# A change to a kernel

A Trainium2 kernel in Tile. Each change is traced through the code before it is run; then its result is given, and at the end why.

## The inputs

From the reference program:

~~~python
D_MODEL = 1024
BATCH = 1
SEQ = 512
DEPTH = 1
POOL_WINDOWS = (2, 4, 8, 16)
N_POOL_GROUPS = len(POOL_WINDOWS)
POOL_WIDTH = D_MODEL // 2
POOL_GROUP = POOL_WIDTH // N_POOL_GROUPS
N_HEADS = 4
HEAD_DIM = D_MODEL // 16
V_HEAD_DIM = 2 * HEAD_DIM
QK_WIDTH = N_HEADS * 2 * HEAD_DIM
ATTN_WIDTH = N_HEADS * V_HEAD_DIM
Q_BLOCK = 128
OFF_POOL = 0
OFF_Q = OFF_POOL + POOL_WIDTH
OFF_K = OFF_Q + QK_WIDTH
OFF_V = OFF_K + QK_WIDTH
OFF_GP = OFF_V + ATTN_WIDTH
OFF_GA = OFF_GP + D_MODEL
IN_WIDTH = OFF_GA + D_MODEL
N_GROUPS = 4
EXPERTS_PER_GROUP = 8
N_EXPERTS = N_GROUPS * EXPERTS_PER_GROUP
TOP_K = 2
D_EXPERT = D_MODEL // 2
ROW_BLOCK = 512
EPS = 1e-6
kernel_name = "hybrid_pool_diffattn_hmoe_block"
_drawn_inputs = setup_inputs
def setup_inputs(seed: int = 0) -> dict:
    key = jax.random.key(seed)
    ks = jax.random.split(key, 24)
    f32 = jnp.float32
    nrm = lambda k, shape, fan: jax.random.normal(k, shape, f32) * (fan ** -0.5)
    gain = lambda k, shape: 1.0 + 0.02 * jax.random.normal(k, shape, f32)
    L = DEPTH
    return {
        "x": jax.random.normal(ks[0], (BATCH, SEQ, D_MODEL), f32),
        "norm1_g": gain(ks[1], (L, D_MODEL)),
        "w_in": nrm(ks[2], (L, D_MODEL, IN_WIDTH), D_MODEL),
        "pool_w": nrm(ks[3], (L, N_POOL_GROUPS, POOL_GROUP, POOL_GROUP), POOL_GROUP),
        "pool_scale": gain(ks[4], (L, POOL_WIDTH)),
        "w_pool_up": nrm(ks[5], (L, POOL_WIDTH, D_MODEL), POOL_WIDTH),
        "q_norm_g": gain(ks[6], (L, HEAD_DIM)),
        "k_norm_g": gain(ks[7], (L, HEAD_DIM)),
        "lambda_q1": 0.1 * jax.random.normal(ks[8], (L, HEAD_DIM), f32),
        "lambda_k1": 0.1 * jax.random.normal(ks[9], (L, HEAD_DIM), f32),
        "lambda_q2": 0.1 * jax.random.normal(ks[10], (L, HEAD_DIM), f32),
        "lambda_k2": 0.1 * jax.random.normal(ks[11], (L, HEAD_DIM), f32),
        "subln_g": gain(ks[12], (L, V_HEAD_DIM)),
        "w_attn_up": nrm(ks[13], (L, ATTN_WIDTH, D_MODEL), ATTN_WIDTH),
        "w_out": nrm(ks[14], (L, D_MODEL, D_MODEL), D_MODEL),
        "norm2_g": gain(ks[15], (L, D_MODEL)),
        "w_router_group": nrm(ks[16], (L, D_MODEL, N_GROUPS), D_MODEL),
        "b_router_group": 0.01 * jax.random.normal(ks[17], (L, N_GROUPS), f32),
        "w_router_expert": nrm(ks[18], (L, D_MODEL, N_EXPERTS), D_MODEL),
        "b_router_expert": 0.01 * jax.random.normal(ks[19], (L, N_EXPERTS), f32),
        "w_expert_gate": nrm(ks[20], (L, N_EXPERTS, D_MODEL, D_EXPERT), D_MODEL),
        "w_expert_up": nrm(ks[21], (L, N_EXPERTS, D_MODEL, D_EXPERT), D_MODEL),
        "w_expert_down": nrm(ks[22], (L, N_EXPERTS, D_EXPERT, D_MODEL), D_EXPERT),
    }
def setup_inputs(seed=0):
    import zlib
    import numpy as np
    out = dict(_drawn_inputs(seed))
    spreads = {}
    factors = {'pool_scale': 11.037,
     'q_norm_g': 3.502,
     'k_norm_g': 5.683,
     'lambda_k1': 8.0,
     'lambda_q2': 8.0,
     'subln_g': 11.306,
     'b_router_group': 20.548,
     'b_router_expert': 16.386,
     'norm2_g': 4.089}
    for name, (base, spread) in spreads.items():
        noise = np.random.default_rng([zlib.crc32(name.encode()), seed]).standard_normal(out[name].shape)
        drawn = base * np.exp(spread * noise) if base else spread * noise
        out[name] = __import__('jax').numpy.asarray(drawn.astype(out[name].dtype))
    for name, factor in factors.items():
        out[name] = (out[name] * factor).astype(out[name].dtype)
    return out
~~~

## The kernel

This version passes the check below. Parts that the changes do not touch are left out, as marked.

~~~python
import math
from contextlib import ExitStack
import concourse.bass as bass
import concourse.tile as tile
from concourse import mybir
from concourse.bass import ds
from concourse._compat import with_exitstack
F32 = mybir.dt.float32
F32R = mybir.dt.float32r
BF16 = mybir.dt.bfloat16
I32 = mybir.dt.int32
AF = mybir.ActivationFunctionType
OP = mybir.AluOpType
AX = mybir.AxisListType
ET = mybir.EngineType
SEQ, D = 512, 1024
NT, ND = SEQ // 128, D // 128
H, HD = 4, 64
POOL_W = (2, 4, 8, 16)
OFF_POOL, OFF_Q, OFF_K, OFF_V, OFF_GP, OFF_GA = 0, 512, 1024, 1536, 2048, 3072
NG, EPG, NE = 4, 8, 32
DE = 512
CAP = 64
NOV = 16
EPS = 1e-6
LAM_INIT = 0.8 - 0.6 * math.exp(-0.3 * 0)
NEG = -1.0e30
NBIG = 21
NSM = 9
@with_exitstack
def hybrid_block_kernel(
    ctx: ExitStack,
    tc: tile.TileContext,
    x: bass.AP,
    norm1_g: bass.AP,
    w_in: bass.AP,
    pool_w: bass.AP,
    pool_scale: bass.AP,
    w_pool_up: bass.AP,
# ... lines 40 to 57 left out
):
# ... lines 59 to 61 left out
    w_in, w_pool_up, w_attn_up, w_out = w_in[0], w_pool_up[0], w_attn_up[0], w_out[0]
    w_gate, w_up, w_down = w_gate[0], w_up[0], w_down[0]
    const = ctx.enter_context(tc.tile_pool(name="const", bufs=1))
    tiny = ctx.enter_context(tc.tile_pool(name="tiny", bufs=3))
    big = ctx.enter_context(tc.tile_pool(name="big", bufs=NBIG))
    sm = ctx.enter_context(tc.tile_pool(name="sm", bufs=NSM))
    psum = ctx.enter_context(tc.tile_pool(name="psum", bufs=8, space=bass.MemoryType.PSUM))
    ctx.enter_context(tc.manual_schedule())
    names = iter(range(10 ** 6))
    def S(shape, dt=F32, name="s"):
        return big.tile(shape, dt, tag="S", name=f"{name}{next(names)}")
    def T(name="t"):
        return sm.tile([128, 528], F32, tag="T", name=f"{name}{next(names)}")
    def bank(name="b", shape=(128, 512)):
        return psum.tile(list(shape), F32, tag="B", name=f"{name}{next(names)}")
    def small(shape, tag, dt=F32, bufs=3):
        return tiny.tile(shape, dt, tag=tag, name=f"{tag}{next(names)}", bufs=bufs)
    mm = nc.tensor.matmul
    tt = nc.vector.tensor_tensor
    ts = nc.vector.tensor_scalar
    stt = nc.vector.scalar_tensor_tensor
    def f(ap):
        return ap.bitcast(F32)
    xt = [S([128, 2, D], name="x") for _ in range(2)]
    def x_tile(t):
        return xt[t // 2][:, t % 2, :]
    def load_x(t):
        nc.sync.dma_start(x_tile(t), x_rows[t * 128:(t + 1) * 128, :])
    def bcast(ap, n):
        return bass.AP(tensor=ap.tensor, offset=ap.offset, ap=[[0, 128], [1, n]])
    def load_piece(w, k0, c0):
        st = S([128, 4, 512], name="w")
        nc.sync.dma_start(st, w[k0 * 128:(k0 + 4) * 128, c0:c0 + 512].rearrange("(k p) c -> p k c", p=128))
        return st
    def split_piece(st):
        hi = S([128, 4, 512], F32R, name="wh")
        nc.scalar.copy(hi, st)
        lo = S([128, 4, 512], F32R, name="wl")
        tt(lo, st, f(hi), op=OP.subtract)
        return hi, lo
    pieces = []
    for c0 in (OFF_Q, OFF_K, OFF_V, OFF_POOL, OFF_GP, OFF_GP + 512, OFF_GA):
        pieces += [(w_in, 0, c0), (w_in, 4, c0)]
    pieces += [(w_pool_up, 0, 0), (w_pool_up, 0, 512), (w_attn_up, 0, 0)]
    pieces += [(w_in, 0, OFF_GA + 512), (w_in, 4, OFF_GA + 512), (w_attn_up, 0, 512)]
    pieces += [(w_out, 0, 0), (w_out, 4, 0), (w_out, 0, 512), (w_out, 4, 512)]
    staged, ready = {}, {}
    n_loaded = [0]
    def stage_next():
        i = n_loaded[0]
        if i < len(pieces):
            staged[i] = load_piece(*pieces[i])
            n_loaded[0] += 1
    def make_ready(i):
        if i < len(pieces) and i not in ready:
            ready[i] = split_piece(staged.pop(i))
    for t in range(NT):
        load_x(t)
        if t == 0:
            g1 = S([128, 2, D], name="g1")[:, 0, :]
            nc.sync.dma_start(g1, bcast(norm1_g, D))
    stage_next()
    stage_next()
    jp = const.tile([128, 128], F32, name="jp")
    nc.gpsimd.iota(jp, pattern=[[1, 128]], base=0, channel_multiplier=-1, allow_small_or_imprecise_dtypes=True)
    ident = const.tile([128, 128], F32, name="ident")
    ts(ident, jp, 0.0, None, op0=OP.is_equal)
    mhalf = const.tile([128, 8], F32, name="mhalf")
    nc.gpsimd.memset(mhalf, -0.5)
    def rsqrt(r, ms):
        nc.gpsimd.tensor_tensor(r, ms, mhalf[:, :ms.shape[-1]], op=OP.pow)
    qk_g = const.tile([128, 2], F32, name="qk_g")
    lam_v = const.tile([128, 4, HD], F32, name="lam_v")
    cols = const.tile([128, 8], F32, name="cols")
    wgrp = S([128, 4, 4, 128], name="wgrp")
    wr = const.tile([128, ND, NG + NE], F32, name="wr")
    br = const.tile([128, NG + NE], F32, name="br")
    def load_consts():
        for i, g in enumerate((q_norm_g, k_norm_g)):
            for m in range(2):
                nc.gpsimd.dma_start(qk_g[m * 64:(m + 1) * 64, i:i + 1],
                                    bass.AP(tensor=g.tensor, offset=g.offset, ap=[[1, 64], [1, 1]]))
        for i, v in enumerate((lambda_q1, lambda_k1, lambda_q2, lambda_k2)):
            nc.gpsimd.dma_start(lam_v[:, i, :], bcast(v, HD))
        nc.gpsimd.dma_start(cols[:, 0:4], bass.AP(tensor=pool_scale.tensor, offset=pool_scale.offset,
                                                  ap=[[1, 128], [128, 4]]))
        nc.gpsimd.dma_start(cols[:, 4:5], bass.AP(tensor=subln_g.tensor, offset=subln_g.offset,
                                                  ap=[[1, 128], [1, 1]]))
        nc.gpsimd.dma_start(wgrp[:, 0], pool_w[0].rearrange("g c d -> c g d"))
        nc.gpsimd.dma_start(wr[:, :, :NG], w_rg[0].rearrange("(p j) n -> p j n", j=ND))
        nc.gpsimd.dma_start(wr[:, :, NG:], w_re[0].rearrange("(p j) n -> p j n", j=ND))
        nc.gpsimd.dma_start(br[:, :NG], bcast(b_rg, NG))
        nc.gpsimd.dma_start(br[:, NG:], bcast(b_re, NE))
    load_consts()
    bias4 = S([128, H, SEQ], name="bias")
    rc = const.tile([128, 16], F32, name="rc")
    neglam = const.tile([128, 1], F32, name="neglam")
    def late_consts():
        dist = T("dist")
        nc.gpsimd.iota(dist[:, :SEQ], pattern=[[-1, SEQ]], base=SEQ - 128, channel_multiplier=1,
                       allow_small_or_imprecise_dtypes=True)
        for h in range(H):
            nc.gpsimd.tensor_scalar(bias4[:, h, :], dist[:, :SEQ], -(2.0 ** (-8.0 * (h + 1) / H)), None, op0=OP.mult)
            nc.gpsimd.affine_select(bias4[:, h, :], bias4[:, h, :], pattern=[[-1, SEQ]], base=SEQ - 128,
                                    channel_multiplier=1, compare_op=OP.is_ge, fill=NEG)
        nc.gpsimd.iota(rc, pattern=[[1, 16]], base=1, channel_multiplier=0, allow_small_or_imprecise_dtypes=True)
        nc.vector.reciprocal(rc, rc)
        ts(qk_g[:, 0:1], qk_g[:, 0:1], HD ** -0.5, None, op0=OP.mult)
        ts(cols[:, 4:5], cols[:, 4:5], 1.0 - LAM_INIT, None, op0=OP.mult)
        lsum = const.tile([128, 2], F32, name="lsum")
        lscr = const.tile([128, HD], F32, name="lscr")
        for i in range(2):
            stt(lscr, lam_v[:, 2 * i, :], 1.0, lam_v[:, 2 * i + 1, :], op0=OP.mult, op1=OP.mult,
                accum_out=lsum[:, i:i + 1])
        nc.scalar.activation(lsum, lsum, AF.Exp)
        stt(neglam, lsum[:, 1:2], -LAM_INIT, lsum[:, 0:1], op0=OP.add, op1=OP.subtract)
    hT = [(S([128, 4, SEQ], F32R, name="hTh"), S([128, 4, SEQ], F32R, name="hTl")) for _ in range(2)]
    rst = const.tile([128, NT], F32, name="rst")
    def h_norm(t):
        xn = S([128, 2, D], name="xn")
        ss = small([128, 1], "ss")
        nc.scalar.activation(xn[:, 1, :], x_tile(t), AF.Square, accum_out=ss)
        ms = small([128, 1], "ms")
        ts(ms, ss, 1.0 / D, EPS, op0=OP.mult, op1=OP.add)
        rsqrt(rst[:, t:t + 1], ms)
        stt(xn[:, 0, :], x_tile(t), rst[:, t:t + 1], g1, op0=OP.mult, op1=OP.mult)
        return xn
    def h_transpose(t, xn):
        for half in range(2):
            p = bank("tx", (128, 4, 128))
            for j in range(4):
                c = half * 4 + j
                nc.tensor.transpose(p[:, j, :], xn[:, 0, c * 128:(c + 1) * 128], ident)
            hi, lo = hT[half]
            s = slice(t * 128, (t + 1) * 128)
            nc.scalar.copy(hi[:, :, s], p)
            tt(lo[:, :, s], p, f(hi[:, :, s]), op=OP.subtract)
    def tok_unit(b, i, kh, t, src, first, last):
        whi, wlo = ready[i]
        ahi, alo = src[kh]
        s = slice(t * 128, (t + 1) * 128)
        for k in range(4):
            mm(b, ahi[:, k, s], whi[:, k, :], start=first and k == 0, stop=False)
            mm(b, ahi[:, k, s], wlo[:, k, :], start=False, stop=False)
            mm(b, alo[:, k, s], whi[:, k, :], start=False, stop=last and k == 3)
    def ch_unit(b, i, blk, src, first, last):
        whi, wlo = ready[i]
        ahi, alo = src
        s = slice(blk * 128, (blk + 1) * 128)
        for k in range(4):
            mm(b, whi[:, k, s], ahi[:, k, :], start=first and k == 0, stop=False)
            mm(b, whi[:, k, s], alo[:, k, :], start=False, stop=False)
            mm(b, wlo[:, k, s], ahi[:, k, :], start=False, stop=last and k == 3)
    qT = S([128, H, SEQ], name="qT")
    kT = S([128, H, SEQ], name="kT")
    vv = S([128, NT, SEQ], name="v")
    def qk_norm(b):
        qs = T("qs")
        sq = T("sq")
        nc.scalar.activation(sq[:, :512], b, AF.Square)
        nc.scalar.copy(qs[:, :512], b)
        ms = small([128, 8], "ms8")
        nc.vector.tensor_reduce(ms, sq[:, :512].rearrange("p (a b) -> p a b", b=HD), axis=AX.X, op=OP.add)
        ts(ms, ms, 1.0 / HD, EPS, op0=OP.mult, op1=OP.add)
        r = small([128, 8], "r8")
        rsqrt(r, ms)
        q3 = qs[:, :512].rearrange("p (a b) -> p a b", b=HD)
        tt(q3, q3, r[:, :, None].to_broadcast([128, 8, HD]), op=OP.mult)
        return qs
    def qk_transpose(qs, which, t):
        p = bank("tq", (128, 4, 128))
        for h in range(H):
            nc.tensor.transpose(p[:, h, :], qs[:, h * 128:(h + 1) * 128], ident)
        dst = (qT, kT)[which]
        nc.scalar.mul(dst[:, :, t * 128:(t + 1) * 128], p, qk_g[:, which:which + 1])
    oT = (S([128, H, SEQ], F32R, name="oTh"), S([128, H, SEQ], F32R, name="oTl"))
    def attention():
        st = {}
        def scores(c):
# ... lines 241 to 330 left out
    def pool_group(g, b):
        w = POOL_W[g]
        PAD = 16
        u = T("u")
        nc.gpsimd.memset(u[:, :PAD], 0.0)
        nc.scalar.copy(u[:, PAD:], b)
        s = u
        k = 1
        while k < w:
            n = T("us")
            nc.gpsimd.memset(n[:, :PAD], 0.0)
            nc.gpsimd.tensor_tensor(n[:, PAD:], s[:, PAD:], s[:, PAD - k:PAD + SEQ - k], op=OP.add)
            s = n
            k *= 2
        d = T("ud")
        stt(d[:, w:SEQ], s[:, PAD + w:], 1.0 / w, u[:, PAD + w:], op0=OP.mult, op1=OP.subtract)
        tt(d[:, :w], s[:, PAD:PAD + w], rc[:, :w], op=OP.mult)
        tt(d[:, :w], d[:, :w], u[:, PAD:PAD + w], op=OP.subtract)
        yield
        p = bank("y")
        mm(p, wgrp[:, 0, g, :], d[:, :SEQ], start=True, stop=True)
        nc.scalar.mul(yT[0][:, g, :], p, cols[:, g:g + 1])
        stt(yT[1][:, g, :], p, cols[:, g:g + 1], f(yT[0][:, g, :]), op0=OP.mult, op1=OP.subtract)
        yield
    late_done = [False]
    bg = []
    def step():
        while bg:
            try:
                next(bg[0])
                return
            except StopIteration:
                bg.pop(0)
    def feed(i):
        stage_next()
        make_ready(i + 1)
    xn = h_norm(0)
    xns = [xn]
    make_ready(0)
    bq = [bank("q") for _ in range(NT)]
    h_transpose(0, xns[0])
    xns.append(h_norm(1))
    for t in range(NT):
        if t + 1 < NT:
            h_transpose(t + 1, xns[t + 1])
        if t + 2 < NT:
            xns.append(h_norm(t + 2))
        tok_unit(bq[t], 0, 0, t, hT, True, False)
    late_consts()
    stage_next()
    make_ready(1)
    pend = []
    def flush_qk(n):
        while len(pend) > n:
            qk_transpose(*pend.pop(0))
    for t in range(NT):
        tok_unit(bq[t], 1, 1, t, hT, False, True)
        if t == 1:
            stage_next()
            make_ready(2)
        flush_qk(1)
        pend.append((qk_norm(bq[t]), 0, t))
    bk = [bank("k") for _ in range(NT)]
    for kh in range(2):
        i = 2 + kh
        for t in range(NT):
            tok_unit(bk[t], i, kh, t, hT, kh == 0, kh == 1)
            if t == 1:
                stage_next()
                make_ready(i + 1)
            flush_qk(1)
            if kh == 1:
                pend.append((qk_norm(bk[t]), 1, t))
    bv = [bank("v") for _ in range(NT)]
    for kh in range(2):
        i = 4 + kh
        for t in range(NT):
            tok_unit(bv[t], i, kh, t, hT, kh == 0, kh == 1)
            if t == 1:
                stage_next()
                make_ready(i + 1)
            flush_qk(0)
            if kh == 1:
                nc.scalar.copy(vv[:, t, :], bv[t])
    att = attention()
    unit_no = [0]
    def between():
        unit_no[0] += 1
        if unit_no[0] % 2 == 0:
            for _ in att:
                break
        else:
            step()
    def ch_group(i0, src2, evac):
        bs = [bank("g") for _ in range(4)]
        for kh in range(len(src2)):
            i = i0 + kh
            for blk in range(4):
                ch_unit(bs[blk], i, blk, src2[kh], kh == 0, kh == len(src2) - 1)
                if blk == 1:
                    stage_next()
                    make_ready(i + 1)
                if kh == len(src2) - 1:
                    evac(blk, bs[blk])
                between()
    def evac_u(g, b):
        gen = pool_group(g, b)
        next(gen)
        bg.append(gen)
    ch_group(6, hT, evac_u)
    gate_raw = {}
    def evac_gate(n):
        gate_raw[n] = S([128, 4, SEQ], name="gate")
        def go(blk, b):
            nc.scalar.copy(gate_raw[n][:, blk, :], b)
        return go
    ch_group(8, hT, evac_gate(0))
    ch_group(10, hT, evac_gate(1))
    ch_group(12, hT, evac_gate(2))
    for _ in att:
        pass
    while bg:
        step()
    def sigmoid(n, blk=None):
        ap = gate_raw[n] if blk is None else gate_raw[n][:, blk, :]
        nc.scalar.activation(ap, ap, AF.Sigmoid)
    merged = [(S([128, 4, SEQ], F32R, name="mh"), S([128, 4, SEQ], F32R, name="ml")) for _ in range(2)]
    def evac_pool(n):
        def go(blk, b):
            tt(gate_raw[n][:, blk, :], b, gate_raw[n][:, blk, :], op=OP.mult)
        return go
    def evac_attn(n):
        def go(blk, b):
            m = T("m")[:, :SEQ]
            tt(m, b, gate_raw[2 + n][:, blk, :], op=OP.mult)
            tt(m, m, gate_raw[n][:, blk, :], op=OP.add)
            hi, lo = merged[n]
            nc.scalar.copy(hi[:, blk, :], m)
            tt(lo[:, blk, :], m, f(hi[:, blk, :]), op=OP.subtract)
        return go
    sigmoid(0)
    ch_group(14, [yT], evac_pool(0))
    sigmoid(1)
    ch_group(15, [yT], evac_pool(1))
    sigmoid(2)
    ch_group(16, [oT], evac_attn(0))
    gate_raw[3] = S([128, 4, SEQ], name="gate")
    acc = [S([128, 2, D], name="acc") for _ in range(2)]
    def acc_t(t):
        return acc[t // 2][:, t % 2, :]
    for t in range(2):
        nc.sync.dma_start(acc[t], x_rows[t * 256:(t + 1) * 256, :].rearrange("(t p) d -> p t d", p=128))
    def evac_ga1(blk, b):
        nc.scalar.activation(gate_raw[3][:, blk, :], b, AF.Sigmoid)
    ch_group(17, hT, evac_ga1)
    ch_group(19, [oT], evac_attn(1))
    g2 = S([128, 2, D], name="g2")[:, 0, :]
    nc.sync.dma_start(g2, bcast(norm2_g, D))
    ew = {}
    order = []
    for e in range(0, NE, 2):
        for w in "gu":
            for half in range(2):
                for par in range(2):
                    order.append((w, e + par, half))
        for half in range(2):
            for par in range(2):
                order.append(("d", e + par, half))
    e_next = [0]
    def expert_ap(w, e, half):
        e = ds(e, 1) if isinstance(e, int) else e
        if w == "d":
            return w_down[e].rearrange("e (p j) n -> p (e j) n", j=4)[:, 2 * half:2 * half + 2, :]
        src = w_gate if w == "g" else w_up
        return src[e].rearrange("e (p j) n -> p (e j) n", j=8)[:, 4 * half:4 * half + 4, :]
    def prefetch(n):
        for _ in range(n):
            if e_next[0] < len(order):
                key = order[e_next[0]]
                e_next[0] += 1
                st = S([128, 2, 1024] if key[0] == "d" else [128, 4, 512], name="e")
                nc.sync.dma_start(st, expert_ap(*key))
                ew[key] = st
    hn = [(S([128, 2, ND, 128], F32R, name="hnh"), S([128, 2, ND, 128], F32R, name="hnl")) for _ in range(2)]
    iota_e = const.tile([128, NE], F32, name="iota_e")
    nc.gpsimd.iota(iota_e, pattern=[[-1, NE]], base=NE, channel_multiplier=0, allow_small_or_imprecise_dtypes=True)
    slot1 = const.tile([128, CAP], F32, name="slot1")
    nc.gpsimd.iota(slot1, pattern=[[1, CAP]], base=1, channel_multiplier=0, allow_small_or_imprecise_dtypes=True)
    ones_b = const.tile([128, 128], BF16, name="ones_b")
    nc.gpsimd.memset(ones_b, 1.0)
    tri = const.tile([128, 128], BF16, name="tri")
    ts(tri, jp, 0.0, None, op0=OP.is_gt)
    A_b = const.tile([128, NT, NE], BF16, name="A_b")
    R1 = const.tile([128, NT, NE], F32, name="R1")
    Wst = const.tile([128, NT, NE, 2], F32R, name="Wst")
    def hn_norm(t):
        a = acc_t(t)
        ss = small([128, 1], "ss")
        scr = S([128, ND, 128], name="hscr")
        nc.scalar.activation(scr.rearrange("p a b -> p (a b)"), a, AF.Square, accum_out=ss)
        ms = small([128, 1], "ms")
        ts(ms, ss, 1.0 / D, EPS, op0=OP.mult, op1=OP.add)
        r = small([128, 1], "r2")
        rsqrt(r, ms)
        stt(scr, a.rearrange("p (q j) -> p j q", j=ND), r, g2.rearrange("p (q j) -> p j q", j=ND),
            op0=OP.mult, op1=OP.mult)
        return scr
    def hn_split(t, scr):
        hi, lo = hn[t // 2]
        nc.scalar.copy(hi[:, t % 2], scr)
        nc.gpsimd.tensor_tensor(lo[:, t % 2], scr, f(hi[:, t % 2]), op=OP.subtract)
    def router(t, scr):
        hnT = S([128, ND, 128], name="hnT")
        for half in range(2):
            p = bank("th", (128, 4, 128))
            for j in range(4):
                nc.tensor.transpose(p[:, j, :], scr[:, half * 4 + j, :], ident)
            (nc.scalar.copy if half else nc.vector.tensor_copy)(hnT[:, half * 4:half * 4 + 4, :], p)
        lgp = bank("lg")
        for j in range(ND):
            mm(lgp[:, :NG + NE], hnT[:, j, :], wr[:, j, :], start=j == 0, stop=j == ND - 1)
        lg = small([128, NG + NE], "lg")
        tt(lg, lgp[:, :NG + NE], br, op=OP.add)
        mg = small([128, 1], "mg")
        nc.vector.tensor_reduce(mg, lg[:, :NG], axis=AX.X, op=OP.max)
        cand = small([128, NE], "cand")
        best = small([128, 1], "best")
        stt(cand[:, :NG], lg[:, :NG], mg, iota_e[:, :NG], op0=OP.is_equal, op1=OP.mult)
        nc.vector.tensor_reduce(best, cand[:, :NG], axis=AX.X, op=OP.max)
        pen = small([128, NG], "pen")
        ts(pen, iota_e[:, :NG], best, NEG, op0=OP.not_equal, op1=OP.mult)
        le = small([128, NG, EPG], "le")
        tt(le, lg[:, NG:].rearrange("p (g e) -> p g e", e=EPG), pen[:, :, None].to_broadcast([128, NG, EPG]),
           op=OP.add)
        le = le.rearrange("p g e -> p (g e)")
        m1 = small([128, 1], "m1")
        nc.vector.tensor_reduce(m1, le, axis=AX.X, op=OP.max)
        c1 = small([128, NE], "c1")
        b1 = small([128, 1], "b1")
        stt(c1, le, m1, iota_e, op0=OP.is_equal, op1=OP.mult)
        nc.vector.tensor_reduce(b1, c1, axis=AX.X, op=OP.max)
        o1 = small([128, NE], "o1")
        ts(o1, iota_e, b1, None, op0=OP.is_equal)
        le2 = small([128, NE], "le2")
        stt(le2, o1, 2.0 * NEG, le, op0=OP.mult, op1=OP.add)
        m2 = small([128, 1], "m2")
        nc.vector.tensor_reduce(m2, le2, axis=AX.X, op=OP.max)
        c2 = small([128, NE], "c2")
        b2 = small([128, 1], "b2")
        stt(c2, le2, m2, iota_e, op0=OP.is_equal, op1=OP.mult)
        nc.vector.tensor_reduce(b2, c2, axis=AX.X, op=OP.max)
        o2 = small([128, NE], "o2")
        ts(o2, iota_e, b2, None, op0=OP.is_equal)
        tt(A_b[:, t, :], o1, o2, op=OP.add)
        rk = bank("rk")
        for s in range(t):
            mm(rk[:, :NE], ones_b, A_b[:, s, :], start=s == 0, stop=False)
        mm(rk[:, :NE], tri, A_b[:, t, :], start=t == 0, stop=True)
        stt(R1[:, t, :], rk[:, :NE], 1.0, A_b[:, t, :], op0=OP.add, op1=OP.mult)
        return lg, le, mg, m1, m2, o1, o2
    def weights(t, vals):
        lg, le, mg, m1, m2, o1, o2 = vals
        nm = small([128, 2], "nm")
        ts(nm[:, 0:1], mg, -1.0, None, op0=OP.mult)
        ts(nm[:, 1:2], m1, -1.0, None, op0=OP.mult)
        ex = small([128, NG + NE], "ex")
        sums = small([128, 2], "sums")
        pv = small([128, 2], "pv")
        nc.scalar.activation(ex[:, :NG], lg[:, :NG], AF.Exp, bias=nm[:, 0:1], accum_out=sums[:, 0:1])
        nc.scalar.activation(ex[:, NG:], le, AF.Exp, bias=nm[:, 1:2], accum_out=sums[:, 1:2])
        nc.scalar.activation(pv[:, 0:1], m1, AF.Exp, bias=nm[:, 1:2])
        nc.scalar.activation(pv[:, 1:2], m2, AF.Exp, bias=nm[:, 1:2])
        rs = small([128, 2], "rs")
        nc.vector.reciprocal(rs, sums)
        pp = small([128, 2], "pp")
        ps = small([128, 1], "ps")
        ts(pp, pv, rs[:, 1:2], None, op0=OP.mult)
        tt(ps, pp[:, 0:1], pp[:, 1:2], op=OP.add)
        rp = small([128, 1], "rp")
        nc.vector.reciprocal(rp, ps)
        ts(pp, pp, rs[:, 0:1], rp, op0=OP.mult, op1=OP.mult)
        wt = small([128, NE], "wt")
        ts(wt, o1, pp[:, 0:1], None, op0=OP.mult)
        stt(wt, o2, pp[:, 1:2], wt, op0=OP.mult, op1=OP.add)
        nc.vector.tensor_copy(Wst[:, t, :, 0], wt)
        tt(Wst[:, t, :, 1], wt, f(Wst[:, t, :, 0]), op=OP.subtract)
    scrs = {}
    for half in range(2):
        bo = [bank("wo") for _ in range(NT)]
        for kh in range(2):
            i = 20 + 2 * half + kh
            for t in range(NT):
                tok_unit(bo[t], i, kh, t, merged, kh == 0, kh == 1)
                if t == 1:
                    stage_next()
                    make_ready(i + 1)
                if kh == 1:
                    a = acc_t(t)[:, half * 512:(half + 1) * 512]
                    tt(a, bo[t], a, op=OP.add)
                    if half == 1:
                        scrs[t] = hn_norm(t)
                        if t > 0:
                            vals = router(t - 1, scrs[t - 1])
                            hn_split(t - 1, scrs[t - 1])
                            weights(t - 1, vals)
    prefetch(10)
    hn_split(NT - 1, scrs[NT - 1])
    vals = router(NT - 1, scrs[NT - 1])
    weights(NT - 1, vals)
    def make_P(e, ne, n_slot, col, sl):
        P = S([128, NT, ne, n_slot], F32R, name="P")
        for t in range(NT):
            tt(P[:, t], sl[:, None, :].to_broadcast([128, ne, n_slot]),
               col[:, t, :, None].to_broadcast([128, ne, n_slot]), op=OP.is_equal)
        return P
    def gather(P, n):
        xT = S([128, ND, n], name="xT")
        per = 512 // n
        Pf = P.rearrange("p t e s -> p t (e s)")
        for j0 in range(0, ND, per):
            b = bank("xg", (128, per, n))
            for j in range(per):
                for t in range(NT):
                    hi, lo = hn[t // 2]
                    mm(b[:, j, :], hi[:, t % 2, j0 + j, :], Pf[:, t, :], start=t == 0, stop=False)
                    mm(b[:, j, :], lo[:, t % 2, j0 + j, :], Pf[:, t, :], start=False, stop=t == NT - 1)
            nc.scalar.copy(xT[:, j0:j0 + per, :], b)
        return xT
    def scatter_mats(Pp, np_, e0, w):
# ... lines 660 to 662 left out
        PT = T("PT")[:, :SEQ].bitcast(F32R)
# ... lines 664 to 671 left out
        for par in range(ne):
# ... lines 673 to 677 left out
        for half in range(2):
# ... lines 679 to 683 left out
    def ffn_h(bg_, bu, np_):
        sg = T("sg")[:, :512]
        nc.scalar.activation(sg[:np_], bg_[:np_], AF.Silu)
        h = T("h")[:, :512].rearrange("p (j q) -> p j q", j=4)
        tt(h[:np_], bu[:np_].rearrange("p (q j) -> p j q", j=4), sg[:np_].rearrange("p (q j) -> p j q", j=4),
           op=OP.mult)
        return h
    def ffn_hT(h, np_):
        b = bank("ht", (128, 4, 128))
        for j in range(4):
            nc.tensor.transpose(b[:, j, :np_], h[:np_, j, :], ident[:np_, :np_])
        hTt = T("hT")[:, :512].rearrange("p (j q) -> p j q", j=4)
        nc.vector.tensor_copy(hTt[:, :, :np_], b[:, :, :np_])
        return hTt
# ... lines 698 to 706 left out
    def y_split(ys, wv, np_):
# ... lines 708 to 712 left out
        return yhl
    def scatter(PT, yhl, np_, done=None):
        for t in range(NT):
            for dh in range(2):
# ... lines 717 to 724 left out
    def take(w, e):
        return [[ew.pop((w, e + par, half)) for par in range(2)] for half in range(2)]
    groups = {}
    def prep_group(g):
        P = make_P(4 * g, 4, CAP, R1[:, :, 4 * g:4 * g + 4], slot1)
        groups[g] = (P, gather(P, 4 * CAP))
    prep_group(0)
    prev = None
    def store(t):
        nc.sync.dma_start(out_rows[t * 128:(t + 1) * 128, :], acc_t(t))
    cnt = bank("cnt")
    for t in range(NT):
        mm(cnt[:, :NE], ones_b, A_b[:, t, :], start=t == 0, stop=t == NT - 1)
    nb = const.tile([128, NE], F32, name="nb")
    ts(nb, cnt[:, :NE], float(CAP), None, op0=OP.is_gt)
    for b in range(2, SEQ // CAP):
        stt(nb, cnt[:, :NE], float(b * CAP), nb, op0=OP.is_gt, op1=OP.add)
    end = const.tile([128, 2, NE], F32, name="end")
# ... lines 743 to 748 left out
    iota_o = const.tile([128, NOV], F32, name="iota_o")
    nc.gpsimd.iota(iota_o, pattern=[[1, NOV]], base=0, channel_multiplier=0, allow_small_or_imprecise_dtypes=True)
    before = const.tile([128, NOV, NE], F32, name="before")
    tt(before, end[:, cur, None, :].to_broadcast([128, NOV, NE]), iota_o[:, :, None].to_broadcast([128, NOV, NE]),
       op=OP.is_le)
    ov = const.tile([128, NOV + 1], F32, name="ov")
# ... lines 755 to 757 left out
    ov_i = const.tile([128, NOV + 1], I32, name="ov_i")
    nc.vector.tensor_copy(ov_i, ov)
    tt(before, before, nb[:, None, :].to_broadcast([128, NOV, NE]), op=OP.mult)
    offs = const.tile([128, NOV], F32, name="offs")
    nc.vector.tensor_reduce(offs, before, axis=AX.X, op=OP.add)
    tt(offs, iota_o, offs, op=OP.subtract)
    ts(offs, offs, 1.0, float(CAP), op0=OP.add, op1=OP.mult)
# ... lines 765 to 768 left out
        c0 = (p % 2) * 2 * CAP
# ... lines 770 to 790 left out
    with tc.For_i(0, n_over, 1) as i:
# ... lines 792 to 803 left out
        P = make_P(0, 1, CAP, rcol[:, :, None], slot1)
# ... lines 805 to 814 left out
_INS = ['x', 'norm1_g', 'w_in', 'pool_w', 'pool_scale', 'w_pool_up', 'q_norm_g', 'k_norm_g', 'lambda_q1', 'lambda_k1',
        'lambda_q2', 'lambda_k2', 'subln_g', 'w_attn_up', 'w_out', 'norm2_g', 'w_router_group', 'b_router_group',
        'w_router_expert', 'b_router_expert', 'w_expert_gate', 'w_expert_up', 'w_expert_down']
_OUTS = [((1, 512, 1024), 'float32')]
def kernel(**inputs):
# ... lines 820 to 824 left out
    for name in _INS:
        a = _np.ascontiguousarray(inputs[name])
        arrays[f"in_{name}_dram"] = a
        args.append(nc.dram_tensor(f"in_{name}_dram", a.shape, mybir.dt.from_np(a.dtype), kind="ExternalInput").ap())
    for i, (shape, dtype) in enumerate(_OUTS):
        args.append(nc.dram_tensor(f"out_{i}_dram", shape, mybir.dt.float32, kind="ExternalOutput").ap())
# ... lines 831 to 835 left out
~~~

## The check

Each version is built for the chip and then run in the instruction-level simulator with its race detector on. The run must end, and the outputs must be finite and agree with the reference within bounds. A version can fail by a data race, a semaphore race, a deadlock, NaN or inf, wrong values, a read of memory that it has not written, or a refusal by the build. The simulator fills memory that was never written with NaN and refuses most reads of bytes that still belong to an earlier tile. Tile gives a tile its slot at its first write; tiles of one tag take their slots in the order in which the code first writes them, while other ready work may be reordered; a deadlock over slots is found when the kernel is built.

## Change 1, to the kernel above

~~~diff
--- before.py
+++ after.py
@@ -27,6 +27,7 @@
 NEG = -1.0e30
 NBIG = 21
 NSM = 9
+LEAD = 6
 @with_exitstack
 def hybrid_block_kernel(
     ctx: ExitStack,
@@ -89,39 +90,55 @@
         nc.sync.dma_start(x_tile(t), x_rows[t * 128:(t + 1) * 128, :])
     def bcast(ap, n):
         return bass.AP(tensor=ap.tensor, offset=ap.offset, ap=[[0, 128], [1, n]])
-    def load_piece(w, k0, c0):
-        st = S([128, 4, 512], name="w")
-        nc.sync.dma_start(st, w[k0 * 128:(k0 + 4) * 128, c0:c0 + 512].rearrange("(k p) c -> p k c", p=128))
-        return st
-    def split_piece(st):
-        hi = S([128, 4, 512], F32R, name="wh")
-        nc.scalar.copy(hi, st)
-        lo = S([128, 4, 512], F32R, name="wl")
-        tt(lo, st, f(hi), op=OP.subtract)
-        return hi, lo
     pieces = []
     for c0 in (OFF_Q, OFF_K, OFF_V, OFF_POOL, OFF_GP, OFF_GP + 512, OFF_GA):
         pieces += [(w_in, 0, c0), (w_in, 4, c0)]
     pieces += [(w_pool_up, 0, 0), (w_pool_up, 0, 512), (w_attn_up, 0, 0)]
     pieces += [(w_in, 0, OFF_GA + 512), (w_in, 4, OFF_GA + 512), (w_attn_up, 0, 512)]
-    pieces += [(w_out, 0, 0), (w_out, 4, 0), (w_out, 0, 512), (w_out, 4, 512)]
+    N_GEMM = len(pieces)
+    pieces += [(w_out, k, None) for k in range(0, ND, 2)]
     staged, ready = {}, {}
-    n_loaded = [0]
-    def stage_next():
-        i = n_loaded[0]
-        if i < len(pieces):
-            staged[i] = load_piece(*pieces[i])
+    n_loaded, n_split = [0], [0]
+    def stage_to(n):
+        while n_loaded[0] < min(n, len(pieces)):
+            i = n_loaded[0]
+            w, k0, c0 = pieces[i]
+            if c0 is None:
+                st = S([128, 2, D], name="w")
+                nc.sync.dma_start(st, w[k0 * 128:(k0 + 2) * 128, :].rearrange("(k p) c -> p k c", p=128))
+            else:
+                st = S([128, 4, 512], name="w")
+                nc.sync.dma_start(st, w[k0 * 128:(k0 + 4) * 128, c0:c0 + 512].rearrange("(k p) c -> p k c", p=128))
+            staged[i] = st
             n_loaded[0] += 1
-    def make_ready(i):
-        if i < len(pieces) and i not in ready:
-            ready[i] = split_piece(staged.pop(i))
-    for t in range(NT):
+    def split_to(n):
+        while n_split[0] < min(n, 4 * len(pieces)):
+            i, c = divmod(n_split[0], 4)
+            wide = pieces[i][2] is None
+            if c == 0:
+                stage_to(i + 1)
+                shape = [128, 2, ND, 128] if wide else [128, 4, 512]
+                ready[i] = (S(shape, F32R, name="wh"), S(shape, F32R, name="wl"))
+            hi, lo = ready[i]
+            if wide:
+                k, hf = divmod(c, 2)
+                src = staged[i][:, k, :].rearrange("p (q j) -> p j q", j=ND)[:, hf * 4:hf * 4 + 4, :]
+                hi, lo = hi[:, k, hf * 4:hf * 4 + 4, :], lo[:, k, hf * 4:hf * 4 + 4, :]
+            else:
+                src, hi, lo = staged[i][:, c, :], hi[:, c, :], lo[:, c, :]
+            nc.scalar.copy(hi, src)
+            tt(lo, src, f(hi), op=OP.subtract)
+            if c == 3:
+                del staged[i]
+                stage_to(i + 3)
+            n_split[0] += 1
+    load_x(0)
+    g1 = S([128, 2, D], name="g1")[:, 0, :]
+    nc.sync.dma_start(g1, bcast(norm1_g, D))
+    stage_to(1)
+    for t in range(1, NT):
         load_x(t)
-        if t == 0:
-            g1 = S([128, 2, D], name="g1")[:, 0, :]
-            nc.sync.dma_start(g1, bcast(norm1_g, D))
-    stage_next()
-    stage_next()
+    stage_to(2)
     jp = const.tile([128, 128], F32, name="jp")
     nc.gpsimd.iota(jp, pattern=[[1, 128]], base=0, channel_multiplier=-1, allow_small_or_imprecise_dtypes=True)
     ident = const.tile([128, 128], F32, name="ident")
@@ -136,35 +153,33 @@
     wgrp = S([128, 4, 4, 128], name="wgrp")
     wr = const.tile([128, ND, NG + NE], F32, name="wr")
     br = const.tile([128, NG + NE], F32, name="br")
-    def load_consts():
-        for i, g in enumerate((q_norm_g, k_norm_g)):
-            for m in range(2):
-                nc.gpsimd.dma_start(qk_g[m * 64:(m + 1) * 64, i:i + 1],
-                                    bass.AP(tensor=g.tensor, offset=g.offset, ap=[[1, 64], [1, 1]]))
-        for i, v in enumerate((lambda_q1, lambda_k1, lambda_q2, lambda_k2)):
-            nc.gpsimd.dma_start(lam_v[:, i, :], bcast(v, HD))
-        nc.gpsimd.dma_start(cols[:, 0:4], bass.AP(tensor=pool_scale.tensor, offset=pool_scale.offset,
-                                                  ap=[[1, 128], [128, 4]]))
-        nc.gpsimd.dma_start(cols[:, 4:5], bass.AP(tensor=subln_g.tensor, offset=subln_g.offset,
-                                                  ap=[[1, 128], [1, 1]]))
-        nc.gpsimd.dma_start(wgrp[:, 0], pool_w[0].rearrange("g c d -> c g d"))
-        nc.gpsimd.dma_start(wr[:, :, :NG], w_rg[0].rearrange("(p j) n -> p j n", j=ND))
-        nc.gpsimd.dma_start(wr[:, :, NG:], w_re[0].rearrange("(p j) n -> p j n", j=ND))
-        nc.gpsimd.dma_start(br[:, :NG], bcast(b_rg, NG))
-        nc.gpsimd.dma_start(br[:, NG:], bcast(b_re, NE))
-    load_consts()
+    for i, g in enumerate((q_norm_g, k_norm_g)):
+        for m in range(2):
+            nc.sync.dma_start(qk_g[m * 64:(m + 1) * 64, i:i + 1],
+                              bass.AP(tensor=g.tensor, offset=g.offset, ap=[[1, 64], [1, 1]]))
+    stage_to(4)
+    for i, v in enumerate((lambda_q1, lambda_k1, lambda_q2, lambda_k2)):
+        nc.sync.dma_start(lam_v[:, i, :], bcast(v, HD))
+    nc.sync.dma_start(cols[:, 0:4], bass.AP(tensor=pool_scale.tensor, offset=pool_scale.offset,
+                                            ap=[[1, 128], [128, 4]]))
+    nc.sync.dma_start(cols[:, 4:5], bass.AP(tensor=subln_g.tensor, offset=subln_g.offset, ap=[[1, 128], [1, 1]]))
+    nc.sync.dma_start(wgrp[:, 0], pool_w[0].rearrange("g c d -> c g d"))
+    nc.sync.dma_start(wr[:, :, :NG], w_rg[0].rearrange("(p j) n -> p j n", j=ND))
+    nc.sync.dma_start(wr[:, :, NG:], w_re[0].rearrange("(p j) n -> p j n", j=ND))
+    nc.sync.dma_start(br[:, :NG], bcast(b_rg, NG))
+    nc.sync.dma_start(br[:, NG:], bcast(b_re, NE))
     bias4 = S([128, H, SEQ], name="bias")
     rc = const.tile([128, 16], F32, name="rc")
     neglam = const.tile([128, 1], F32, name="neglam")
+    dist = T("dist")[:, :SEQ]
+    nc.gpsimd.iota(dist, pattern=[[-1, SEQ]], base=SEQ - 128, channel_multiplier=1,
+                   allow_small_or_imprecise_dtypes=True)
+    nc.gpsimd.affine_select(dist, dist, pattern=[[-1, SEQ]], base=SEQ - 128, channel_multiplier=1,
+                            compare_op=OP.is_ge, fill=-NEG)
+    nc.gpsimd.iota(rc, pattern=[[1, 16]], base=1, channel_multiplier=0, allow_small_or_imprecise_dtypes=True)
     def late_consts():
-        dist = T("dist")
-        nc.gpsimd.iota(dist[:, :SEQ], pattern=[[-1, SEQ]], base=SEQ - 128, channel_multiplier=1,
-                       allow_small_or_imprecise_dtypes=True)
         for h in range(H):
-            nc.gpsimd.tensor_scalar(bias4[:, h, :], dist[:, :SEQ], -(2.0 ** (-8.0 * (h + 1) / H)), None, op0=OP.mult)
-            nc.gpsimd.affine_select(bias4[:, h, :], bias4[:, h, :], pattern=[[-1, SEQ]], base=SEQ - 128,
-                                    channel_multiplier=1, compare_op=OP.is_ge, fill=NEG)
-        nc.gpsimd.iota(rc, pattern=[[1, 16]], base=1, channel_multiplier=0, allow_small_or_imprecise_dtypes=True)
+            ts(bias4[:, h, :], dist, -(2.0 ** (-8.0 * (h + 1) / H)), None, op0=OP.mult)
         nc.vector.reciprocal(rc, rc)
         ts(qk_g[:, 0:1], qk_g[:, 0:1], HD ** -0.5, None, op0=OP.mult)
         ts(cols[:, 4:5], cols[:, 4:5], 1.0 - LAM_INIT, None, op0=OP.mult)
@@ -352,21 +367,22 @@
         nc.scalar.mul(yT[0][:, g, :], p, cols[:, g:g + 1])
         stt(yT[1][:, g, :], p, cols[:, g:g + 1], f(yT[0][:, g, :]), op0=OP.mult, op1=OP.subtract)
         yield
-    late_done = [False]
-    bg = []
-    def step():
-        while bg:
-            try:
-                next(bg[0])
-                return
-            except StopIteration:
-                bg.pop(0)
-    def feed(i):
-        stage_next()
-        make_ready(i + 1)
-    xn = h_norm(0)
-    xns = [xn]
-    make_ready(0)
+    tasks = []
+    unit_no = [0]
+    def tick():
+        unit_no[0] += 1
+        u = unit_no[0]
+        extra = max(0, u - 4 * (N_GEMM - 2)) if u < 4 * N_GEMM else 8
+        split_to(u + LEAD + extra)
+        due = [x for x in tasks if x[0] <= u]
+        for x in due:
+            tasks.remove(x)
+        for x in due:
+            x[1]()
+    def after(n, fn):
+        tasks.append((unit_no[0] + n, fn))
+    xns = [h_norm(0)]
+    split_to(4)
     bq = [bank("q") for _ in range(NT)]
     h_transpose(0, xns[0])
     xns.append(h_norm(1))
@@ -376,67 +392,51 @@
         if t + 2 < NT:
             xns.append(h_norm(t + 2))
         tok_unit(bq[t], 0, 0, t, hT, True, False)
+        unit_no[0] += 1
+        if t >= 1:
+            split_to(4 + 2 * t - 1)
     late_consts()
-    stage_next()
-    make_ready(1)
-    pend = []
-    def flush_qk(n):
-        while len(pend) > n:
-            qk_transpose(*pend.pop(0))
+    split_to(8)
+    def qk_done(b, which, t):
+        qs = qk_norm(b)
+        after(2, lambda: qk_transpose(qs, which, t))
     for t in range(NT):
         tok_unit(bq[t], 1, 1, t, hT, False, True)
-        if t == 1:
-            stage_next()
-            make_ready(2)
-        flush_qk(1)
-        pend.append((qk_norm(bq[t]), 0, t))
+        qk_done(bq[t], 0, t)
+        tick()
     bk = [bank("k") for _ in range(NT)]
     for kh in range(2):
-        i = 2 + kh
         for t in range(NT):
-            tok_unit(bk[t], i, kh, t, hT, kh == 0, kh == 1)
-            if t == 1:
-                stage_next()
-                make_ready(i + 1)
-            flush_qk(1)
+            tok_unit(bk[t], 2 + kh, kh, t, hT, kh == 0, kh == 1)
             if kh == 1:
-                pend.append((qk_norm(bk[t]), 1, t))
+                qk_done(bk[t], 1, t)
+            tick()
+    att = attention()
+    def att_step():
+        for _ in att:
+            after(2, att_step)
+            break
+    after(3, att_step)
     bv = [bank("v") for _ in range(NT)]
     for kh in range(2):
-        i = 4 + kh
         for t in range(NT):
-            tok_unit(bv[t], i, kh, t, hT, kh == 0, kh == 1)
-            if t == 1:
-                stage_next()
-                make_ready(i + 1)
-            flush_qk(0)
+            tok_unit(bv[t], 4 + kh, kh, t, hT, kh == 0, kh == 1)
             if kh == 1:
                 nc.scalar.copy(vv[:, t, :], bv[t])
-    att = attention()
-    unit_no = [0]
-    def between():
-        unit_no[0] += 1
-        if unit_no[0] % 2 == 0:
-            for _ in att:
-                break
-        else:
-            step()
+            tick()
     def ch_group(i0, src2, evac):
         bs = [bank("g") for _ in range(4)]
         for kh in range(len(src2)):
             i = i0 + kh
             for blk in range(4):
                 ch_unit(bs[blk], i, blk, src2[kh], kh == 0, kh == len(src2) - 1)
-                if blk == 1:
-                    stage_next()
-                    make_ready(i + 1)
                 if kh == len(src2) - 1:
                     evac(blk, bs[blk])
-                between()
+                tick()
     def evac_u(g, b):
         gen = pool_group(g, b)
         next(gen)
-        bg.append(gen)
+        after(5, lambda: next(gen))
     ch_group(6, hT, evac_u)
     gate_raw = {}
     def evac_gate(n):
@@ -447,13 +447,9 @@
     ch_group(8, hT, evac_gate(0))
     ch_group(10, hT, evac_gate(1))
     ch_group(12, hT, evac_gate(2))
-    for _ in att:
-        pass
-    while bg:
-        step()
-    def sigmoid(n, blk=None):
-        ap = gate_raw[n] if blk is None else gate_raw[n][:, blk, :]
-        nc.scalar.activation(ap, ap, AF.Sigmoid)
+    def sigmoid(n):
+        for blk in range(4):
+            nc.scalar.activation(gate_raw[n][:, blk, :], gate_raw[n][:, blk, :], AF.Sigmoid)
     merged = [(S([128, 4, SEQ], F32R, name="mh"), S([128, 4, SEQ], F32R, name="ml")) for _ in range(2)]
     def evac_pool(n):
         def go(blk, b):
@@ -472,30 +468,30 @@
     ch_group(14, [yT], evac_pool(0))
     sigmoid(1)
     ch_group(15, [yT], evac_pool(1))
+    for _ in att:
+        pass
     sigmoid(2)
     ch_group(16, [oT], evac_attn(0))
     gate_raw[3] = S([128, 4, SEQ], name="gate")
+    def evac_ga1(blk, b):
+        nc.scalar.activation(gate_raw[3][:, blk, :], b, AF.Sigmoid)
+    ch_group(17, hT, evac_ga1)
+    stage_to(len(pieces))
     acc = [S([128, 2, D], name="acc") for _ in range(2)]
     def acc_t(t):
         return acc[t // 2][:, t % 2, :]
     for t in range(2):
         nc.sync.dma_start(acc[t], x_rows[t * 256:(t + 1) * 256, :].rearrange("(t p) d -> p t d", p=128))
-    def evac_ga1(blk, b):
-        nc.scalar.activation(gate_raw[3][:, blk, :], b, AF.Sigmoid)
-    ch_group(17, hT, evac_ga1)
-    ch_group(19, [oT], evac_attn(1))
     g2 = S([128, 2, D], name="g2")[:, 0, :]
     nc.sync.dma_start(g2, bcast(norm2_g, D))
+    ch_group(19, [oT], evac_attn(1))
     ew = {}
     order = []
     for e in range(0, NE, 2):
-        for w in "gu":
+        for w in "gud":
             for half in range(2):
                 for par in range(2):
                     order.append((w, e + par, half))
-        for half in range(2):
-            for par in range(2):
-                order.append(("d", e + par, half))
     e_next = [0]
     def expert_ap(w, e, half):
         e = ds(e, 1) if isinstance(e, int) else e
@@ -523,34 +519,50 @@
     A_b = const.tile([128, NT, NE], BF16, name="A_b")
     R1 = const.tile([128, NT, NE], F32, name="R1")
     Wst = const.tile([128, NT, NE, 2], F32R, name="Wst")
-    def hn_norm(t):
-        a = acc_t(t)
-        ss = small([128, 1], "ss")
-        scr = S([128, ND, 128], name="hscr")
-        nc.scalar.activation(scr.rearrange("p a b -> p (a b)"), a, AF.Square, accum_out=ss)
+    xg = {}
+    sel = {}
+    def x2_half(t, hf, b):
+        if t % 2 == 0 and hf == 0:
+            xg[t // 2] = S([128, 2, ND, 128], name="xg")
+        jj = slice(hf * 4, hf * 4 + 4)
+        a = acc_t(t).rearrange("p (q j) -> p j q", j=ND)[:, jj, :]
+        b3 = b.rearrange("p (j q) -> p j q", j=4)
+        tt(a, b3, a, op=OP.add)
+        v = xg[t // 2][:, t % 2, jj, :]
+        tt(v, a, g2.rearrange("p (q j) -> p j q", j=ND)[:, jj, :], op=OP.mult)
+        if hf == 0:
+            sel[t] = {"ss": small([128, 2], "ss2")}
+        nc.scalar.activation(T("sq2")[:, :512].rearrange("p (j q) -> p j q", j=4), a, AF.Square,
+                             accum_out=sel[t]["ss"][:, hf:hf + 1])
+    def x2_rstd(t):
+        ss = sel[t]["ss"]
         ms = small([128, 1], "ms")
-        ts(ms, ss, 1.0 / D, EPS, op0=OP.mult, op1=OP.add)
-        r = small([128, 1], "r2")
-        rsqrt(r, ms)
-        stt(scr, a.rearrange("p (q j) -> p j q", j=ND), r, g2.rearrange("p (q j) -> p j q", j=ND),
-            op0=OP.mult, op1=OP.mult)
-        return scr
-    def hn_split(t, scr):
+        tt(ms, ss[:, 0:1], ss[:, 1:2], op=OP.add)
+        ts(ms, ms, 1.0 / D, EPS, op0=OP.mult, op1=OP.add)
+        sel[t]["r"] = small([128, 1], "r2")
+        rsqrt(sel[t]["r"], ms)
+    def hn_split(t):
         hi, lo = hn[t // 2]
-        nc.scalar.copy(hi[:, t % 2], scr)
-        nc.gpsimd.tensor_tensor(lo[:, t % 2], scr, f(hi[:, t % 2]), op=OP.subtract)
-    def router(t, scr):
-        hnT = S([128, ND, 128], name="hnT")
-        for half in range(2):
-            p = bank("th", (128, 4, 128))
-            for j in range(4):
-                nc.tensor.transpose(p[:, j, :], scr[:, half * 4 + j, :], ident)
-            (nc.scalar.copy if half else nc.vector.tensor_copy)(hnT[:, half * 4:half * 4 + 4, :], p)
-        lgp = bank("lg")
-        for j in range(ND):
-            mm(lgp[:, :NG + NE], hnT[:, j, :], wr[:, j, :], start=j == 0, stop=j == ND - 1)
+        src = xg[t // 2][:, t % 2]
+        nc.scalar.mul(hi[:, t % 2], src, sel[t]["r"])
+        for hf in range(2):
+            jj = slice(hf * 4, hf * 4 + 4)
+            stt(lo[:, t % 2, jj], src[:, jj], sel[t]["r"], f(hi[:, t % 2, jj]), op0=OP.mult, op1=OP.subtract)
+    def rt_transpose(t, hf):
+        sel[t]["T", hf] = T("xgT")[:, :512].rearrange("p (j q) -> p j q", j=4)
+        p = bank("th", (128, 4, 128))
+        for j in range(4):
+            nc.tensor.transpose(p[:, j, :], xg[t // 2][:, t % 2, hf * 4 + j, :], ident)
+        nc.scalar.copy(sel[t]["T", hf], p)
+    def rt_logits(t, hf):
+        if hf == 0:
+            sel[t]["lgp"] = bank("lg")
+        for j in range(hf * 4, hf * 4 + 4):
+            mm(sel[t]["lgp"][:, :NG + NE], sel[t]["T", hf][:, j % 4, :], wr[:, j, :], start=j == 0, stop=j == ND - 1)
+    def rt_select(t):
+        q = sel[t]
         lg = small([128, NG + NE], "lg")
-        tt(lg, lgp[:, :NG + NE], br, op=OP.add)
+        stt(lg, q.pop("lgp")[:, :NG + NE], q["r"], br, op0=OP.mult, op1=OP.add)
         mg = small([128, 1], "mg")
         nc.vector.tensor_reduce(mg, lg[:, :NG], axis=AX.X, op=OP.max)
         cand = small([128, NE], "cand")
@@ -582,14 +594,15 @@
         o2 = small([128, NE], "o2")
         ts(o2, iota_e, b2, None, op0=OP.is_equal)
         tt(A_b[:, t, :], o1, o2, op=OP.add)
+        q["v"] = (lg, le, mg, m1, m2, o1, o2)
+    def rt_rank(t):
         rk = bank("rk")
         for s in range(t):
             mm(rk[:, :NE], ones_b, A_b[:, s, :], start=s == 0, stop=False)
         mm(rk[:, :NE], tri, A_b[:, t, :], start=t == 0, stop=True)
         stt(R1[:, t, :], rk[:, :NE], 1.0, A_b[:, t, :], op0=OP.add, op1=OP.mult)
-        return lg, le, mg, m1, m2, o1, o2
-    def weights(t, vals):
-        lg, le, mg, m1, m2, o1, o2 = vals
+    def rt_weights(t):
+        lg, le, mg, m1, m2, o1, o2 = sel[t]["v"]
         nm = small([128, 2], "nm")
         ts(nm[:, 0:1], mg, -1.0, None, op0=OP.mult)
         ts(nm[:, 1:2], m1, -1.0, None, op0=OP.mult)
@@ -614,29 +627,44 @@
         stt(wt, o2, pp[:, 1:2], wt, op0=OP.mult, op1=OP.add)
         nc.vector.tensor_copy(Wst[:, t, :, 0], wt)
         tt(Wst[:, t, :, 1], wt, f(Wst[:, t, :, 0]), op=OP.subtract)
-    scrs = {}
-    for half in range(2):
-        bo = [bank("wo") for _ in range(NT)]
-        for kh in range(2):
-            i = 20 + 2 * half + kh
-            for t in range(NT):
-                tok_unit(bo[t], i, kh, t, merged, kh == 0, kh == 1)
-                if t == 1:
-                    stage_next()
-                    make_ready(i + 1)
-                if kh == 1:
-                    a = acc_t(t)[:, half * 512:(half + 1) * 512]
-                    tt(a, bo[t], a, op=OP.add)
-                    if half == 1:
-                        scrs[t] = hn_norm(t)
-                        if t > 0:
-                            vals = router(t - 1, scrs[t - 1])
-                            hn_split(t - 1, scrs[t - 1])
-                            weights(t - 1, vals)
-    prefetch(10)
-    hn_split(NT - 1, scrs[NT - 1])
-    vals = router(NT - 1, scrs[NT - 1])
-    weights(NT - 1, vals)
+    def out_unit(b, t, hf, kq):
+        s = slice(t * 128, (t + 1) * 128)
+        ahi, alo = merged[kq]
+        for k in range(4):
+            whi, wlo = ready[N_GEMM + 2 * kq + k // 2]
+            wh = whi[:, k % 2, hf * 4:hf * 4 + 4, :].rearrange("p j q -> p (j q)")
+            wl = wlo[:, k % 2, hf * 4:hf * 4 + 4, :].rearrange("p j q -> p (j q)")
+            first, last = kq == 0 and k == 0, kq == 1 and k == 3
+            mm(b, ahi[:, k, s], wh, start=first, stop=False)
+            mm(b, ahi[:, k, s], wl, start=False, stop=False)
+            mm(b, alo[:, k, s], wh, start=False, stop=last)
+    for t in range(NT):
+        for hf in range(2):
+            b = bank("wo")
+            for kq in range(2):
+                out_unit(b, t, hf, kq)
+                if kq == 1:
+                    x2_half(t, hf, b)
+                    if hf == 1:
+                        x2_rstd(t)
+                    if t < NT - 1 or hf == 0:
+                        after(1, lambda t=t, hf=hf: rt_transpose(t, hf))
+                        after(2, lambda t=t, hf=hf: rt_logits(t, hf))
+                        if hf == 1:
+                            after(2, lambda t=t: rt_select(t))
+                            after(2, lambda t=t: hn_split(t))
+                            after(4, lambda t=t: rt_rank(t))
+                            after(4, lambda t=t: rt_weights(t))
+                tick()
+    t = NT - 1
+    rt_transpose(t, 1)
+    rt_logits(t, 1)
+    rt_select(t)
+    rt_rank(t)
+    hn_split(t)
+    rt_weights(t)
+    for x in tasks:
+        x[1]()
     def make_P(e, ne, n_slot, col, sl):
         P = S([128, NT, ne, n_slot], F32R, name="P")
         for t in range(NT):
@@ -728,6 +756,7 @@
     def prep_group(g):
         P = make_P(4 * g, 4, CAP, R1[:, :, 4 * g:4 * g + 4], slot1)
         groups[g] = (P, gather(P, 4 * CAP))
+    prefetch(12)
     prep_group(0)
     prev = None
     def store(t):
~~~

### Trace

1. The hunks, in order.
- `LEAD = 6`: integer.
- `stage_to`/`split_to` replace whole-piece staging and splitting. Tag "S" (21 slots); w_out becomes four wide pieces `[128, 2, D]`.
- Constants move from the gpsimd queue to sync; `dist` is a "T" tile held until `late_consts`; the mask fill enters before the slope.
- `tick`, `after`, `tasks` replace `step`, `between`, `pend`, `bg`.
- Q, K, V loops: transposes delayed by two ticks; attention starts during V.
- `ch_group`, `evac_u`, `sigmoid`: pool tail after 5 ticks; sigmoid in four parts.
- acc and g2 loads move; the order loop becomes `"gud"`.
- The norm2/router block is split into `x2_half`, `x2_rstd`, `rt_*` and `hn_split`, with tiles "xg", "xgT", "ss2".
- The output projection goes token by token; `prefetch(10)` becomes `prefetch(12)`, later.

2. Are the weights split before each unit reads them? Start: `split_to(4)` completes piece 0. The four first units run `split_to(5)`, `(7)`, `(9)`, so piece 1 is complete and piece 2 begun. Afterwards `split_to(u + LEAD + extra)` runs with u units done; the next unit needs chunks up to 4*(u//4)+4, at most u+4. At u=5 the bound is 11; at u=40 it is 46 against 44. Covered through u=79.

3. Do the wide pieces arrive in time? N_GEMM is 14+3+3 = 20, so the chunks end at 96. At u=80 the bound is 94; the first `out_unit` with kq=0 reads pieces 20 and 21, done at 88. After it, u=81 gives 95. The kq=1 unit for hf=0 reads piece 23 chunks c=0 and c=2 (`divmod(c, 2)`), numbers 92 and 94, both below 95. The first hf=1 unit follows u=82, bound 96. The missing chunk 95 is hf=1 only, so no unwritten read.

4. Are w_out rows and columns paired correctly? Row block kq*4+k is in piece 20+2*kq+k//2 at index k%2, as `ready[N_GEMM + 2 * kq + k // 2]` says. Columns are stored [j, q] for column 8q+j, and `a` uses the same view of `acc_t(t)`. `xg` has that layout, and `wr` is loaded as "(p j) n", so transposed block j meets `wr[:, j, :]`. Values agree.

5. Is the router arithmetic the same? Previously r multiplied the vector before the matmul; now `stt(lg, ..., q["r"], br, mult, add)` multiplies the logits. r is per token, on the logits' partition, so this is equal up to rounding. `ss` has two columns, both written by `accum_out`, then added in `x2_rstd`. `hn_split` writes hi as src*r and lo as src*r minus hi. It holds.

6. Is every deferred task run in order? For t=0: rt_transpose(0,0) at tick 82, logits at 83, rt_transpose(0,1) at 84, logits/select/split at 85, rank and weights at 87. For t=2 the last is due at 95, and the loop ends at 96. The t=3 hf=0 tasks are due at 94 and 95; hf=1 is called directly afterwards. Default arguments bind t and hf. Ranks run 0..3, after each `A_b[:, t, :]`. `tasks` is then empty, so `for x in tasks` rebinds nothing.

7. Mask: filled entries are 1e30 times slopes of 2^-2 to 2^-8, at least 3.9e27 in size and negative, which exponentiates to zero beside ordinary scores. Unfilled entries match the old product. `bias4` is now written by VectorE from SBUF, which is legal.

8. Does attention read K or V too early? K units are indices 12..15 for kh=1; the last transpose is due at tick 17. `after(3, att_step)` at unit 16 gives tick 19. The vv rows are copied before ticks 21, 22, 23, 24; attention steps fall at 19, 21, 23, 25. Step 1 precedes all vv writes; the block order and the step that first reads vv are in left-out lines. This stays a risk, not a finding.

9. Slots of "S" at the end phase. At tick 78: oT 2, gates 1 and 3 2, merged 4, ready 19..22 8, staged 22 and 23 2, acc 2, g2 1: 21. NBIG is 21. In the out loop, merged 4, ready 20..23 8, acc 2, g2 1, xg1 1, hn 4: 20; xg0's last reader `hn_split(1)` runs at tick 89, before xg1's first write in unit 89's `x2_half`... that order needs a check.

10. Correction to step 9: `hn_split(1)` is registered in unit 87 with unit_no 87, so it is due at tick 89, which closes unit 88. Unit 89 writes xg1 afterwards. Even with both, the total is 21 at most.

11. Slots in the middle. The weight peak is 8, at u=4m+3: ready m, m+1, m+2 and staged m+2, m+3. At u=35: hT 4, wgrp 1, bias/qT/kT/vv 4, oT 2, yT 2, weights 8: 21. wgrp's last read is at tick 36, before gate 0 in unit 36. At u=47: hT 4, attention inputs 4, oT 2, yT 2, gates 2, weights 8: 22 if all attention inputs are still live. Is that a cycle? The 22nd write is wl of piece 13 on VectorE, and ready 11 is freed by PE's unit 47, the very next one. Fourteen attention steps have run by then. If the last scores are done, bias, qT and kT are free and the total is 19. If not, PE must get past one attention step while VectorE waits; whether it can lies in left-out `scores`. No printed line makes a cycle certain.

12. "T" slots (9). At unit 31, three earlier `d` tiles wait, plus u, s, n of group 3: 6, leaving 3 for attention. If a `us` memset on gpsimd waits, d0's matmul at tick 33 sits on PE behind unit 32, whose banks are freed by the ScalarE copies into u; d0 is already written, so it can be released. If instead the wait falls on u, attention's own tiles decide, unseen.

13. PSUM: wo, th, lg and rk hold at most a handful of the 8 banks; Tile guards same-bank access by two engines within a tile, and the Trainium skill's PSUM page asks just such ordering per bank. Each group's first matmul has start=True; lg is alone in its bank across its two halves.

14. `prefetch(12)`: acc 2, hn 4, 12 pieces, P and xT 2: 20 when group 0 is prepared. Later prefetch calls are left out. The sync DMAs now carrying the constants are plain copies, legal there.

15. Weighing: order, indices, arithmetic and first writes close. The riskiest new access is the early attention beside the larger weight window (steps 8 and 11); PE's next unit releasing ready 11 is the printed line that relieves it. A slot deadlock is the leading alternative, an early vv read second. The exact 21 at tick 78 and the chunk-95 fit indicate consistent counts. Forecast: it passes.

Verdict before the run: it passes the check (chance of passing: 66 in 100).

### Result

The version passed the check.

## Why change 1 passed

A near version deadlocked:

~~~text
DeadlockException: Deadlock detected!
Tile e451_2421 (needed by I-2422, InstDMACopy from kernel.py::508) is waiting for a slot of tag 'S' of pool 'big' (bufs=21); all of that tag's slots are held by acc415_2211, acc416_2212, e446_2411, e447_2413, e448_2415, e449_2417, e450_2419, g2417_2215, mh365_1814, mh367_1816, ml366_1815, ml368_1817, wh409_2165, wh412_2203, wh424_2259, wh428_2303, wl410_2166, wl413_2204, wl425_2260, wl429_2304, xg435_2351.
If the tiles on a line above must be live at the same time, raise bufs= for their tag or give some of them another tag.
  line 863, in kernel: with tile.TileContext(nc) as tc:
~~~

From that version to this one:

~~~diff
--- before.py
+++ after.py
@@ -550,15 +550,14 @@
             stt(lo[:, t % 2, jj], src[:, jj], sel[t]["r"], f(hi[:, t % 2, jj]), op0=OP.mult, op1=OP.subtract)
     def rt_transpose(t, hf):
-        if hf == 0:
-            sel[t]["T"] = S([128, ND, 128], name="xgT")
+        sel[t]["T", hf] = T("xgT")[:, :512].rearrange("p (j q) -> p j q", j=4)
         p = bank("th", (128, 4, 128))
         for j in range(4):
             nc.tensor.transpose(p[:, j, :], xg[t // 2][:, t % 2, hf * 4 + j, :], ident)
-        nc.scalar.copy(sel[t]["T"][:, hf * 4:hf * 4 + 4, :], p)
+        nc.scalar.copy(sel[t]["T", hf], p)
     def rt_logits(t, hf):
         if hf == 0:
             sel[t]["lgp"] = bank("lg")
         for j in range(hf * 4, hf * 4 + 4):
-            mm(sel[t]["lgp"][:, :NG + NE], sel[t]["T"][:, j, :], wr[:, j, :], start=j == 0, stop=j == ND - 1)
+            mm(sel[t]["lgp"][:, :NG + NE], sel[t]["T", hf][:, j % 4, :], wr[:, j, :], start=j == 0, stop=j == ND - 1)
     def rt_select(t):
         q = sel[t]
@@ -640,5 +639,4 @@
             mm(b, ahi[:, k, s], wl, start=False, stop=False)
             mm(b, alo[:, k, s], wh, start=False, stop=last)
-    PRE = {}
     for t in range(NT):
         for hf in range(2):
@@ -659,6 +657,4 @@
                             after(4, lambda t=t: rt_weights(t))
                 tick()
-        if t == 0:
-            prefetch(14)
     t = NT - 1
     rt_transpose(t, 1)
@@ -761,4 +757,5 @@
         P = make_P(4 * g, 4, CAP, R1[:, :, 4 * g:4 * g + 4], slot1)
         groups[g] = (P, gather(P, 4 * CAP))
+    prefetch(12)
     prep_group(0)
     prev = None
~~~

The easiest place to break is tag "S" (21 slots) in the output projection. There `merged` holds 4, pieces 20 to 23 hold 8, `acc` 2, `g2` 1, `hn` 4, and one `xg`, or two at most: 20 or 21.

This version keeps expert weights out of that window: `prefetch(12)` stands after the loop and the last token's tail, just before `prep_group(0)`. By then `merged`, the w_out splits, `g2` and `xg` have had their last printed readers. acc 2, hn 4, 12 pieces, P and xT make 20.

The near version called `prefetch(14)` when `t == 0`. Its message lists 16 holders from the projection (acc 2, g2, four mh/ml, eight wh/wl, xg435) plus five pieces, e446 to e450; e451 waits. By the stated Tile rule, tiles of one tag are first written in code order, so `hn`, token 1's `xgT` (in that version still tag "S") and the second `xg`, written later in code, queue behind e451. No `out_unit` reads them, but the router work on the same engines does: `rt_logits` on TensorE reads `xgT`. The later projection units can stand behind that work and so never release `merged` and the w_out pieces. That would close the cycle; this link is likely, since the message lists only holders.

`xgT` also moved from "S" to "T". No xgT is among the holders, and whether that move was needed is not run.

On a chip. No chip run of this version is shown, and a pass in the simulator leaves that open.

The trace in hindsight. The deciding steps are 9, 10 and 14: 20 or 21 slots during the projection, then 20 when group 0 is prepared; each recounts correctly. They reach the right resource, but step 15 calls the early attention the riskiest access and never names the prefetch position as what keeps the loop within 21, nor does any step count `xgT` in "T".

Steps 8, 11 and 12 rested on left-out attention lines. The pass settles that the 22 of step 11 caused no slot cycle, that no early `vv` read occurred, and that "T" did not lock. Step 14 left the later prefetch calls open; those too built.

To carry over. When prefetches share a slot tag with a running loop, count the slots at the point where the prefetch is issued, and check whether tiles the loop must still write for the first time queue behind the prefetched ones.
